# A change to a kernel

A Trainium2 kernel in Tile for eight cores. Each change is traced through the code before it is run; then its result is given, and at the end why.

## The inputs

From the reference program:

~~~python
D_MODEL = 2048
BATCH = 1
SEQ = 1024
DEPTH = 1
DEC_BATCH = 1
DEC_SEQ = 512
PAST_LEN = 128
N_META = 16
MIX_WIDTH = D_MODEL
F_GROUPS = 4
F_GROUP_DIM = 128
F_WIDTH = F_GROUPS * F_GROUP_DIM
MLA_HEADS = 8
Q_LORA = 768
KV_LORA = 512
QK_NOPE = 128
QK_ROPE = 64
V_HEAD = 128
MLA_WIDTH = MLA_HEADS * V_HEAD
ROPE_THETA = 10000.0
DIFF_HEADS = 4
DIFF_QK = 64
DIFF_V = 2 * DIFF_QK
DIFF_WIDTH = DIFF_HEADS * DIFF_V
REL_BUCKETS = 32
REL_MAX_DIST = 128
Q_BLOCK = 128
NORM_EPS = 1e-6
IN_SIZES = [F_WIDTH, Q_LORA, KV_LORA, QK_ROPE,
            DIFF_HEADS * 2 * DIFF_QK, DIFF_HEADS * 2 * DIFF_QK, DIFF_WIDTH, MIX_WIDTH]
IN_WIDTH = sum(IN_SIZES)
IN_SPLITS = [int(v) for v in np.cumsum(IN_SIZES[:-1])]
kernel_name = 'hybrid_fnet_mla_diffattn_encoder'
_drawn_inputs = setup_float32
def setup_float32(seed: int = 0) -> dict:
    key = jax.random.key(0)
    ks = jax.random.split(key, 20)
    nrm = jax.random.normal
    f32 = jnp.float32
    return {
        'x_prompt': nrm(ks[0], (BATCH, SEQ, D_MODEL), f32),
        'x_sample': nrm(ks[1], (DEC_BATCH, DEC_SEQ, D_MODEL), f32),
        'meta_tokens': nrm(ks[2], (N_META, D_MODEL), f32),
        'rel_bias': 0.1 * nrm(ks[3], (REL_BUCKETS, DIFF_HEADS), f32),
        'final_norm': 1.0 + 0.01 * nrm(ks[4], (D_MODEL,), f32),
        'norm_w': 1.0 + 0.01 * nrm(ks[5], (DEPTH, D_MODEL), f32),
        'w_in': nrm(ks[6], (DEPTH, D_MODEL, IN_WIDTH), f32) * D_MODEL ** -0.5,
        'w_fmix': nrm(ks[7], (DEPTH, F_GROUPS, F_GROUP_DIM, F_GROUP_DIM), f32) * F_GROUP_DIM ** -0.5,
        'q_norm': 1.0 + 0.01 * nrm(ks[8], (DEPTH, Q_LORA), f32),
        'w_uq': nrm(ks[9], (DEPTH, Q_LORA, MLA_HEADS * (QK_NOPE + QK_ROPE)), f32) * Q_LORA ** -0.5,
        'kv_norm': 1.0 + 0.01 * nrm(ks[10], (DEPTH, KV_LORA), f32),
        'w_ukv': nrm(ks[11], (DEPTH, KV_LORA, MLA_HEADS * (QK_NOPE + V_HEAD)), f32) * KV_LORA ** -0.5,
        'lam_q1': 0.1 * nrm(ks[12], (DEPTH, DIFF_QK), f32),
        'lam_k1': 0.1 * nrm(ks[13], (DEPTH, DIFF_QK), f32),
        'lam_q2': 0.1 * nrm(ks[14], (DEPTH, DIFF_QK), f32),
        'lam_k2': 0.1 * nrm(ks[15], (DEPTH, DIFF_QK), f32),
        'diff_norm': 1.0 + 0.01 * nrm(ks[16], (DEPTH, DIFF_V), f32),
        'w_o': nrm(ks[17], (DEPTH, MIX_WIDTH, D_MODEL), f32) * MIX_WIDTH ** -0.5,
    }
def setup_float32(seed=0):
    import zlib
    import numpy as np
    out = dict(_drawn_inputs(seed))
    spreads = {}
    factors = {'rel_bias': 12.562,
     'final_norm': 187.014,
     'norm_w': 8.0,
     'q_norm': 28.314,
     'kv_norm': 30.299,
     'lam_q1': 3.529,
     'lam_q2': 200.0,
     'diff_norm': 200.0}
    for name, (base, spread) in spreads.items():
        noise = np.random.default_rng([zlib.crc32(name.encode()), seed]).standard_normal(out[name].shape)
        drawn = base * np.exp(spread * noise) if base else spread * noise
        out[name] = __import__('jax').numpy.asarray(drawn.astype(out[name].dtype))
    for name, factor in factors.items():
        out[name] = (out[name] * factor).astype(out[name].dtype)
    return out
def setup_inputs():
    return {k: jnp.asarray(v).astype(jnp.bfloat16) for k, v in setup_float32(0).items()}
~~~

## The kernel

This version passes the check below. Parts that the changes do not touch are left out, as marked.

~~~python
import numpy as np
import concourse.bass as bass
import concourse.tile as tile
from concourse import mybir
BF = mybir.dt.bfloat16
F16 = mybir.dt.float16
F32 = mybir.dt.float32
I32 = mybir.dt.int32
ACT = mybir.ActivationFunctionType
OP = mybir.AluOpType
AX = mybir.AxisListType
GROUPS = [list(range(8))]
C8 = ("core_a", "core_b", "hbm")
NP_, NS_ = 1040, 528
OFF = 1100
FLEN = 2304
QSCALE = 1.0 / np.sqrt(192.0)
def input_shard_spec():
    return {
        "x_prompt": (None, C8, None),
        "x_sample": (None, C8, None),
        "w_uq": (None, None, C8),
        "w_ukv": (None, None, C8),
        "rel_bias": (None, ("core_a", "core_b")),
        "w_fmix": (None, ("core_a", "core_b"), None, None),
    }
def _bucket(rel):
    n = np.abs(rel)
    large = 8 + sum((n >= t).astype(np.int64) for t in (12, 16, 23, 32, 46, 64, 91))
    return (rel > 0) * 16 + np.where(n < 8, n, large)
def _rope(pos):
    inv = np.float32(10000.0) ** (-np.arange(0, 64, 2, dtype=np.float32) / np.float32(64))
    ang = (pos.astype(np.float32)[:, None] * inv[None, :]).astype(np.float32)
    c, s = np.cos(ang).T, np.sin(ang).T
    return np.concatenate([c, c, -s, s], 0)
def _seq_table(n, nt, tiles):
    t = np.arange(1, nt + 1)
    pos = np.concatenate([np.arange(16, n), np.arange(16)])
    ang = 2 * np.pi * ((pos[:, None] * t[None, :]) % n) / n
    sc = 0.5 / np.sqrt(n)
    out = np.zeros((2, tiles * 128, nt), np.float32)
    out[0, :n] = np.cos(ang) * sc
    out[1, :n] = -np.sin(ang) * sc
    return out.reshape(2 * tiles, 128, nt).astype(np.float16)
def _consts():
    k = {}
# ... lines 47 to 63 left out
    for r in range(8):
        pos = np.concatenate([16 + 64 * r + np.arange(64), np.arange(16), 16 + 128 * r + np.arange(128)])
        own.append(_rope(pos))
    k["ropeown"] = np.stack(own).astype(np.float16)
    rel = np.arange(FLEN) - OFF
# ... lines 69 to 75 left out
    k["coef"] = cf
    return k
def kernel(tc, ins, outs):
    nc = tc.nc
    V, S, PE, G = nc.vector, nc.scalar, nc.tensor, nc.gpsimd
    pid = nc.sync.partition_id()
    par = pid % 2
    C = {n: nc.inline_tensor(a, name="c_" + n) for n, a in _consts().items()}
    w_in = ins["w_in"][0].rearrange("(k p) c -> p k c", p=128)
    frow = nc.dram_tensor("frow_scratch", [1, FLEN], F16)
    with tc.sbuf_pool(name="sb", bufs=1) as sb, tc.psum_pool(name="ps", bufs=2) as ps, tc.manual_schedule():
        cur = {}
        def at(base):
            cur["o"] = base
        def T(name, shape, dt, bufs=1, tag=None, offset=None):
            size = int(np.prod(shape[1:])) * {BF: 2, F16: 2, F32: 4, I32: 4}[dt]
            size = (size + 31) // 32 * 32
            o = cur["o"] if offset is None else offset
            t = sb.tile(shape, dt, name=name, offset=o, bufs=bufs, **({"tag": tag} if tag else {}))
            if offset is None:
                cur["o"] = o + size * bufs
            return t
        def pS(dt=F32):
            return ps.tile([128, 1024], F32, name="pS", tag="S")
        def pT(dt=F32):
            return ps.tile([128, 512 if dt == F32 else 1024], dt, name="pT" + str(dt)[-3:], tag="T")
        def pA(dt=F32):
            return ps.tile([128, 512 if dt == F32 else 1024], dt, name="pA" + str(dt)[-3:], tag="A")
        def dep(ins, on):
            tc.add_manual_dep(ins.ins, on.ins.name, mybir.DependencyInfo(mybir.DependencyClass.Sync, mybir.DependencyReason.DATA))
# ... lines 106 to 110 left out
        NJ = [64, 64, 32, 32]
        rcvmd = [T(f"rcvmd{i}", [128, 8, 2, NJ[i]], BF) for i in range(4)]
        WOWN = cur["o"]
        wv = T("wv", [128, 16, 130], BF)
        wqk = T("wqk", [128, 16, 128], BF)
        wu = T("wu", [128, 16, 128], BF)
        wgm = T("wgm", [128, 16, 128], BF)
        wgfd = T("wgfd", [128, 16, 128], BF)
        RA = cur["o"]
        PERS = RA + 65536
        at(PERS)
        ident = T("ident", [128, 128], F16)
        dup = T("dup", [128, 128], F16)
        rev = T("rev", [128, 128], F16)
        identb = T("identb", [128, 128], BF)
        onesb = T("onesb", [128, 128], BF)
        pairM = T("pairM", [128, 128], F32)
        coef = T("coef", [128, 4], F32)
        lamt = T("lamt", [128, 4], F32)
        gN = T("gN", [128, 16], F32)
        gC = T("gC", [128, 10], F32)
        gD = T("gD", [128, 1], F32)
        graw = T("graw", [128, 32], BF)
        ropeO = T("ropeO", [128, 208], F16)
        cM = T("cM", [128, 11, 16], F16)
        qk = [T(f"qk{c}", [128, 512], F16) for c in range(3)]
        kdS = T("kdS", [128, 528], F16)
        kdP = T("kdP", [128, 1040], F16)
        vdS = T("vdS", [128, 4, 128], F16)
        vdP = T("vdP", [128, 8, 128], F16)
        vdM = T("vdM", [128, 128], F16)
        gm = [T(f"gm{c}", [128, 512], BF) for c in range(3)]
        krS = T("krS", [128, 8, 64], F16)
        krP = T("krP", [128, 8, 128], F16)
        fgsrc = T("fgsrc", [128, 8, 3, 2, 64], BF)
        TBP = T("TBP", [128, 1872], BF)
        TBS0 = cur["o"]
        TBS = T("TBS", [128, 912], BF)
        NSM = 32
        small = T("small", [128, 4], F32, bufs=NSM, tag="small")
        assert cur["o"] <= 212800, cur["o"]
        nsm = [0]
        def sm():
            nsm[0] += 1
            return sb.tile([128, 4], F32, name=f"sm{nsm[0]}", tag="small", bufs=NSM, offset=cur_small)
        cur_small = cur["o"] - NSM * 32
        at(RA)
        xa = T("xa", [80, 2048], BF)
# ... lines 159 to 161 left out
        CSQ = cur["o"]
        csq = T("csq", [128, 10, 208], BF)
        cvar = T("cvar", [128, 2, 208], F32)
        cS = T("cS", [128, 11, 64], F16)
        cP = T("cP", [128, 11, 128], F16)
        NWC = 6
        WCOFF = cur["o"]
# ... lines 169 to 174 left out
        wf = T("wf", [128, 128], BF)
        assert cur["o"] <= PERS, cur["o"] - PERS
        ohoff = WOWN - 3 * 2048
        oh = T("oh", [32, FLEN], F16, offset=ohoff)
        rb = T("rb", [32, 1], BF, offset=ohoff + 2 * FLEN)
        HP = T("HP", [128, 1872], F16, offset=ohoff)
        HS = T("HS", [128, 912], F16, offset=ohoff + 3744)
        diag = [T(f"diag{i}", [128, 128], F16, offset=WCOFF - 4224 - 1664 - 4160 - 8320 + 4096 + 256 * i) for i in range(2)]
        nc.sync.dma_start(out=xa[0:64, :], in_=ins["x_sample"][0])
        nc.scalar.dma_start(out=xa[64:80, :], in_=ins["meta_tokens"][:, :])
        nc.sync.dma_start(out=xb[:, :], in_=ins["x_prompt"][0])
        nc.scalar.dma_start(out=ident[:], in_=C["ident"][:])
        nc.scalar.dma_start(out=graw[:, 0:16], in_=ins["norm_w"][0].rearrange("(k p) -> p k", p=128))
        wc = []
        SY = nc.sync
        def load_wc(k):
            t = sb.tile([128, 1408], BF, name=f"wc{k}", tag="wc", bufs=NWC, offset=WCOFF)
            d = nc.sync.dma_start(out=t[:, 0:1344], in_=w_in[:, k, 512:1856])
            wc.append(t)
            return d
        for k in range(4):
            load_wc(k)
        nc.sync.dma_start(out=oh[:], in_=C["onehot"][:])
        nc.sync.dma_start(out=rb[:], in_=ins["rel_bias"][:, :])
        nc.sync.dma_start(out=rev[:], in_=C["rev"][:])
        nc.sync.dma_start(out=wqk[:, :, 0:64], in_=w_in[:, :, bass.ds(pid * 64 + 1856, 64)])
        nc.sync.dma_start(out=wqk[:, :, 64:128], in_=w_in[:, :, bass.ds(pid * 64 + 2368, 64)])
        def rsqrt_pool(v, tmp, outy):
            yi = tmp.bitcast(I32)
            G.tensor_scalar(yi, v.bitcast(I32), -0.5, 1597463007.0, OP.mult, OP.add)
            for it in range(2):
                G.tensor_tensor(outy, tmp, tmp, OP.mult)
                G.tensor_tensor(outy, outy, v, OP.mult)
                G.tensor_scalar(outy, outy, -0.5, 1.5, OP.mult, OP.add)
                G.tensor_tensor(tmp, tmp, outy, OP.mult)
            return tmp
        def rsqrt(v, tmp, outy):
            yi = tmp.bitcast(I32)
            V.tensor_scalar(yi, v.bitcast(I32), -0.5, 1597463007.0, OP.mult, OP.add)
            y = tmp
            for it in range(2):
                V.tensor_tensor(outy, y, y, OP.mult)
                V.scalar_tensor_tensor(outy, outy, -0.5, v, OP.mult, OP.mult)
                V.scalar_tensor_tensor(y, outy, 1.5, y, OP.add, OP.mult)
            return y
        sq, vv, t1, t2 = sm(), sm(), sm(), sm()
        V.memset(sq[:], 1.0)
        for x, np_, o in ((xa, 80, 0), (xb, 128, 2)):
            S.activation(xj1[0:np_, :], x[:, 0:1024], ACT.Square, accum_out=sq[0:np_, o:o + 1])
            V.tensor_tensor_reduce(out=xj2[0:np_, :], in0=x[:, 1024:2048], in1=x[:, 1024:2048], scale=1.0, scalar=0.0, op0=OP.mult, op1=OP.add, accum_out=sq[0:np_, o + 1:o + 2])
        V.tensor_reduce(vv[:, 0:2], sq[:].rearrange("p (a b) -> p a b", a=2), AX.X, OP.add)
        V.tensor_scalar(vv[:, 0:2], vv[:, 0:2], 1.0 / 2048, 1e-6, OP.mult, OP.add)
        rs = rsqrt(vv[:, 0:2], t1[:, 0:2], t2[:, 0:2])
        for i in range(2):
            V.tensor_scalar(diag[i][:], ident[:], rs[:, i:i + 1], None, OP.mult)
        V.tensor_copy(gN[:], graw[:, 0:16])
        last_ev = None
        for x, np_, lo, dg in ((xa, 80, 0, diag[0]), (xb, 128, 80, diag[1])):
            for q in range(4):
                p = pA()
                pv = p[:, 0:4 * np_].rearrange("p (k t) -> p k t", k=4)
                for kk in range(4):
                    k = q * 4 + kk
                    PE.matmul(pv[:, kk, :], x[:, k * 128:(k + 1) * 128], dg[0:np_, 0:np_], start=True, stop=True)
                if q % 2 == 0:
                    gb = gN[:, q * 4:q * 4 + 4].unsqueeze(2).to_broadcast([128, 4, np_])
                    V.tensor_tensor(hown[:, q * 4:q * 4 + 4, lo:lo + np_], pv, gb, OP.mult)
                else:
                    for kk in range(4):
                        k = q * 4 + kk
                        last_ev = S.activation(hown[:, k, lo:lo + np_], pv[:, kk, :], ACT.Copy, scale=gN[:, k:k + 1])
        def kcopy(k, E_):
            E_.tensor_copy(wc[k][:, 1344:1376], wc[k][:, 1312:1344])
            E_.tensor_copy(wc[k][:, 1376:1408], wc[k][:, 1280:1312])
# ... lines 249 to 260 left out
        def gather(cc, i, out, in_, pat="R p k f -> S p R k f"):
            inc = cc.remote_dma_broadcast_einops(out, in_, remote_sem=cc.sems[i], repeat=pat)
            tr = cc.last_trigger
            cc.wait_inc(cc.sems[i], inc, acquire=[out])
            return tr
        def a2a(cc, i, out, in_, pat):
            inc = cc.remote_dma_broadcast_einops(out, in_, remote_sem=cc.sems[i], rearrange=pat)
            cc.wait_inc(cc.sems[i], inc, acquire=[out])
        def gather2(i, out, lo):
            tr, inc = [], 0
            for z in range(2):
                ks = slice(z * 8, z * 8 + 8)
                inc += cc.remote_dma_broadcast_einops(out[:, :, ks, :], hown[:, ks, lo:lo + 64], remote_sem=cc.sems[i], repeat="R p k f -> S p R k f")
                tr.append(cc.last_trigger)
            cc.wait_inc(cc.sems[i], inc, acquire=[out])
            return tr[0]
        gather2(0, hall[0][:], 0)
        dep(gather2(1, hall[1][:], 80), lwu)
# ... lines 279 to 298 left out
        G.tensor_copy(identb[:], ident[:])
        G.memset(kdS[64:128, :], 0.0)
        G.memset(kdP[64:128, :], 0.0)
        G.memset(vdM[:], 0.0)
        frt = frow[:].tensor
        def bias1():
            for n in range(5):
                w = min(512, FLEN - n * 512)
                p = pA()
                PE.matmul(p[0:1, 0:w], rb[:], oh[:, n * 512:n * 512 + w], start=True, stop=True)
                S.copy(oh[0:1, n * 512:n * 512 + w], p[0:1, 0:w])
            nc.sync.dma_start(out=frow[:], in_=oh[0:1, :])
            for tl, wd, w0, st in ((HP, 1872, 848, 128), (HS, 912, 400, 64)):
                for hf in range(2):
                    nc.sync.dma_start(out=tl[hf * 64:(hf + 1) * 64, :], in_=bass.AP(frt, OFF - w0 - 63 - st * hf, [[1, 64], [1, wd]]))
        def table(dst, src, rv, a, b, copy):
            p = pS()
            for n in range(a, b, 512):
                w = min(512, b - n)
                PE.matmul(p[:, n - a:n - a + w], rv[:], src[:, n:n + w], start=True, stop=True)
            copy(dst[:, a:b], p[:, 0:b - a])
        banks = []
        s0, s1 = pS(), pS()
        t0, t1_ = pT(), pT()
        for tl in (s0[:, 0:512], s0[:, 512:1024], s1[:, 0:512], s1[:, 512:1024], t0[:, :], t1_[:, :]):
            banks.append(tl)
        def cslot(j):
            b = banks[j // 2]
            return b[:, (j % 2) * 208:(j % 2) * 208 + 208]
        def cstep(k):
            if k >= 4:
                kcopy(k, G)
            for j in range(11):
                PE.matmul(cslot(j), wc[k][:, j * 128:(j + 1) * 128], hown[:, k, :],
                          start=(k == 0 and j % 2 == 0), stop=(k == 15), skip_group_check=True)
        th_off = RA
        nat = lambda c: slice(None) if c == 0 else slice((c - 1) * 64, c * 64)
        def gate(p, out, views):
            t = sb.tile([128, 512], F32, name="th_", tag="th", bufs=2, offset=th_off)
            S.activation(t[:], p[:, :], ACT.Tanh, scale=0.5)
            for o_, i_ in views:
                V.scalar_tensor_tensor(o_(out), i_(t[:]), 1.0, i_(p[:, :]), OP.add, OP.mult)
        def col(w, c):
            p = pA()
            for k in range(16):
                PE.matmul(p[:, :], w[:, k, :], hall[c][:, :, k, :], start=(k == 0), stop=(k == 15))
            return p
        def r8(a):
            return a.rearrange("p (r j) -> p r j", r=8)
        def qviews(c):
            if c < 2:
                return [(lambda a: a, lambda a: a)]
            return [(lambda a, h=h: a[:, h * 256:(h + 1) * 256].rearrange("p (r j) -> p r j", r=8),
                     lambda a, h=h: a.rearrange("p (r j) -> p r j", r=8)[:, :, h * 32:(h + 1) * 32]) for h in range(2)]
        def col_qk(c, p=None):
            p = p or col(wqk, c)
            for o_, i_ in qviews(c):
                S.activation(o_(qk[c][:]), i_(p[:, :]), ACT.Copy, scale=0.125)
            kd = kdS if c == 0 else kdP
            V.tensor_copy(r8(kd[0:64, 16:])[:, :, nat(c)], r8(p[64:128, :]))
        ropeoff = 16384
        uS = T("uS", [128, 256], F16, offset=RA + 4096)
        uP = T("uP", [128, 512], F16, offset=RA + 4608)
        uM = T("uM", [64, 16], F16, offset=RA + 5632)
        u64 = T("u64", [128, 16], F32, offset=RA + 5664)
        wuF = wu[:].bitcast(F16)
        def fold_u():
            V.scalar_tensor_tensor(wuF[:, :, 1:64], wu[:, :, 127:64:-1], coef[:, 2:3], wu[:, :, 1:64], OP.mult, OP.add)
            V.tensor_copy(wuF[:, :, 0:1], wu[:, :, 0:1])
        def r4(a):
            return a.rearrange("p (r j) -> p r j", r=4)
        def col_u(c):
            p = pA()
            for k in range(16):
                for h in range(2):
                    PE.matmul(p[h * 64:(h + 1) * 64, 0:256], wuF[:, k, 0:64], hall[c][:, 4 * h:4 * h + 4, k, :], start=(k == 0), stop=(k == 15))
            S.copy(r4((uS if c == 0 else uP)[:])[:, :, nat(c)], r4(p[:, 0:256]))
        def col_gm(c):
            gate(col(wgm, c), gm[c][:], qviews(c))
        def col_gfd(c):
            gate(col(wgfd, c), fgsrc[:, :, c, 1, :], [(lambda a: a, r8)])
        for k in range(4):
            cstep(k)
# ... lines 382 to 398 left out
        krp = T("krp", [128, 208], F16, offset=RA + 7232)
        V.tensor_tensor(krp[:], cslot(10), ropeO[:], OP.mult)
        for j in range(10):
            V.tensor_scalar(craw[:, j, :], cslot(j), gC[:, j:j + 1], None, OP.mult)
            S.activation(csq[:, j, :], cslot(j), ACT.Square)
        col_qk(2, p2)
        col_u(2)
        S.copy(wv[:, :, 128:129], wu[:, :, 64:65])
        pa = pT()
        PE.matmul(pa[:, 0:208], dup[:], krp[:], start=True, stop=True)
        S.copy(cS[:, 10, :], pa[:, 0:64])
        S.copy(cM[:, 10, :], pa[:, 64:80])
        S.copy(cP[:, 10, :], pa[:, 80:208])
        pa = pT()
        for j in range(6):
            PE.matmul(pa[:, 0:208], onesb[:], csq[:, j, :], start=(j == 0), stop=(j == 5))
        for j in range(6, 10):
            PE.matmul(pa[:, 208:416], onesb[:], csq[:, j, :], start=(j == 6), stop=(j == 9))
        V.tensor_scalar(cvar[:, 0, :], pa[:, 0:208], 1.0 / 768, 1e-6, OP.mult, OP.add)
        V.tensor_scalar(cvar[:, 1, :], pa[:, 208:416], 1.0 / 512, 1e-6, OP.mult, OP.add)
        cr1 = T("cr1", [128, 2, 208], F32, offset=CSQ)
        cr2 = T("cr2", [128, 2, 208], F32, offset=CSQ + 2048)
        y = rsqrt(cvar[:, :, 0:80], cr1[:, :, 0:80], cr2[:, :, 0:80])
        for lo, hi, dst in ((0, 64, cS), (64, 80, cM)):
            for (j0, j1, z) in ((0, 6, 0), (6, 10, 1)):
                rb_ = cr1[:, z, lo:hi].unsqueeze(1).to_broadcast([128, j1 - j0, hi - lo])
                V.tensor_tensor(dst[:, j0:j1, :], craw[:, j0:j1, lo:hi], rb_, OP.mult)
        gather(cc, 2 + 1, callS[:], cS[:])
        rsqrt(cvar[:, :, 80:208], cr1[:, :, 80:208], cr2[:, :, 80:208])
        for (j0, j1, z) in ((0, 6, 0), (6, 10, 1)):
            rb_ = cr1[:, z, 80:208].unsqueeze(1).to_broadcast([128, j1 - j0, 128])
            V.tensor_tensor(cP[:, j0:j1, :], craw[:, j0:j1, 80:208], rb_, OP.mult)
        gather(cc, 3 + 1, callP[:], cP[:])
        at(WCOFF)
        xfS = T("xfS", [128, 4, 128], F16)
        xfP = T("xfP", [128, 8, 128], F16)
        amat = T("amat", [128, 128], F16)
        a64b = T("a64b", [128, 128], F16)
        xfM = T("xfM", [128, 128], F16)
        wq = T("wq", [128, 6, 256], BF)
        wkv = T("wkv", [128, 4, 256], BF)
        yfP = T("yfP", [128, 512], BF)
        yfQ = T("yfQ", [128, 1024], BF)
        ropeT = T("ropeT", [128, 1024], F16)
        nc.sync.dma_start(out=ropeT[:], in_=C["rope"][:])
        lq = T("lq", [128, 4, 64], BF)
        lpr = T("lpr", [128, 64], F32)
        assert cur["o"] <= WCOFF + NWC * 2816, cur["o"]
        for i, n in enumerate(("lam_q1", "lam_k1", "lam_q2", "lam_k2")):
            a = ins[n][:]
            nc.sync.dma_start(out=lq[:, i, :], in_=bass.AP(a.tensor, 0, [[0, 128], [1, 64]]))
        nc.sync.dma_start(out=wkv[:], in_=ins["w_ukv"][0].rearrange("(k p) c -> p k c", p=128))
        nc.sync.dma_start(out=wq[:, :, 0:192], in_=ins["w_uq"][0].rearrange("(k p) c -> p k c", p=128))
        pm = pA()
        G.memset(xfM[:], 0.0)
        for k in range(16):
            PE.matmul(pm[:, 0:16], wqk[:, k, :], hown[:, k, 64:80], start=(k == 0), stop=(k == 15))
        for k in range(16):
            PE.matmul(pm[0:64, 16:32], wuF[:, k, 0:64], hown[:, k, 64:80], start=(k == 0), stop=(k == 15))
        for k in range(16):
            PE.matmul(pm[0:16, 128:257], hown[:, k, 64:80], wv[:, k, 0:129], start=(k == 0), stop=(k == 15))
        V.tensor_copy(kdS[0:64, 0:16], pm[64:128, 0:16])
        V.tensor_copy(kdP[0:64, 0:16], pm[64:128, 0:16])
        V.tensor_copy(uM[:], pm[0:64, 16:32])
        V.tensor_copy(vdM[0:16, :], pm[0:16, 128:256])
        V.tensor_copy(u64[0:16, 12:13], pm[0:16, 256:257])
        col_gm(2)
        col_gfd(2)
        def vd_tiles(dst, slot, lts):
            p = pT()
            for t, (a0, r0, a1, r1) in enumerate(lts):
                for k in range(16):
                    PE.matmul(p[0:64, t * 129:(t + 1) * 129], a0[:, r0, k, :], wv[:, k, 0:129], start=(k == 0), stop=(k == 15))
                    PE.matmul(p[64:128, t * 129:(t + 1) * 129], a1[:, r1, k, :], wv[:, k, 0:129], start=(k == 0), stop=(k == 15))
            pv = p[:, 0:258].rearrange("p (a b) -> p a b", a=2)
            S.copy(dst, pv[:, :, 0:128])
            V.tensor_copy(u64[:, slot:slot + 2].unsqueeze(2), pv[:, :, 128:129])
        def vd_P(n):
            vd_tiles(vdP[:, 2 * n:2 * n + 2, :], 4 + 2 * n, [(hall[1], t, hall[2], t) for t in (2 * n, 2 * n + 1)])
        p = pT()
        for z in range(2):
            PE.matmul(p[:, z * 128:(z + 1) * 128], dmat[:, z * 128:(z + 1) * 128], wf[:], start=True, stop=True)
        S.copy(amat[:], p[:, 0:128])
        S.copy(a64b[:], p[:, 128:256])
        sgn = coef[:, 2:3]
        def outer(dst, np_, slot, n):
            G.tensor_tensor(dst, u64[0:np_, slot:slot + n].unsqueeze(2).to_broadcast([np_, n, 128]), a64b[0:np_, :].unsqueeze(1).to_broadcast([np_, n, 128]), OP.mult)
        def fx(a):
            p = pS()
            hs = slice(a * 64, (a + 1) * 64)
            flat = lambda x: x.rearrange("p a b -> p (a b)")
            outer(xfS[:, 2 * a:2 * a + 2, :], 128, 2 * a, 2)
            if a == 0:
                outer(xfM[0:16, :].unsqueeze(1), 16, 12, 1)
            outer(xfP[:, 4 * a:4 * a + 4, :], 128, 4 + 4 * a, 4)
            for t in range(2):
                PE.matmul(p[:, t * 128:(t + 1) * 128], uS[hs, t * 128:(t + 1) * 128], amat[hs, :], start=True, stop=True)
            if a == 0:
                PE.matmul(p[0:16, 256:384], uM[:], amat[hs, :], start=True, stop=True)
            for t in range(4):
                PE.matmul(p[:, 512 + t * 128:512 + (t + 1) * 128], uP[hs, t * 128:(t + 1) * 128], amat[hs, :], start=True, stop=True)
            xs = flat(xfS[:, 2 * a:2 * a + 2, :])
            V.tensor_tensor(xs, p[:, 0:256], xs, OP.add)
            if a == 0:
                V.tensor_tensor(xfM[0:16, :], p[0:16, 256:384], xfM[0:16, :], OP.add)
            xp = flat(xfP[:, 4 * a:4 * a + 4, :])
            V.tensor_tensor(xp, p[:, 512:1024], xp, OP.add)
        def seq_S():
            p = pT()
            for t in range(5):
                PE.matmul(p[:, 0:264], xfS[:, t, :] if t < 4 else xfM[:], tabS[:, t, :], start=(t == 0), stop=(t == 4))
            S.copy(yfP[:, 0:249], p[:, 15:264])
            V.tensor_scalar(yfP[:, 249:512], p[:, 262::-1], sgn, None, OP.mult)
            G.tensor_copy(fgsrc[:, :, 0, 0, :], r8(yfP[:, 0:512]))
        def seq_P():
            p = pS()
            for t in range(9):
                lt = xfP[:, t, :] if t < 8 else xfM[:]
                PE.matmul(p[:, 0:512], lt, tabP[:, t, 0:512], start=(t == 0), stop=(t == 8))
                PE.matmul(p[:, 512:520], lt, tabP[:, t, 512:520], start=(t == 0), stop=(t == 8))
            S.copy(yfQ[:, 0:505], p[:, 15:520])
            V.tensor_scalar(yfQ[:, 505:1024], p[:, 518::-1], sgn, None, OP.mult)
            G.tensor_copy(fgsrc[:, :, 1:3, 0, :], yfQ[:].rearrange("p (r c j) -> p r c j", r=8, c=2))
            a2a(cc, 5, rcvfg[:].rearrange("p r c k j -> p r (c k j)"), fgsrc[:].rearrange("p r c k j -> p r (c k j)"), "R p S f -> S p R f")
        wo_d = ins["w_o"][0].rearrange("(k p) c -> p k c", p=128)
        for i in range(2):
            V.tensor_tensor_reduce(out=lpr[:], in0=lq[:, 2 * i, :], in1=lq[:, 2 * i + 1, :], scale=1.0, scalar=0.0, op0=OP.mult, op1=OP.add, accum_out=lamt[:, i:i + 1])
        S.activation(lamt[:, 0:2], lamt[:, 0:2], ACT.Exp)
        V.tensor_tensor(lamt[:, 2:3], lamt[:, 0:1], lamt[:, 1:2], OP.subtract)
        V.tensor_scalar(lamt[:, 2:3], lamt[:, 2:3], 0.2, None, OP.add)
        V.scalar_tensor_tensor(lamt[:, 3:4], lamt[:, 2:3], coef[:, 1:2], coef[:, 0:1], OP.mult, OP.add)
        def load_wo(z):
            w_ = T("wo_a" if z == 0 else "wo_b", [128, 8, 2048], BF, offset=RA + 32768 * z)
            for k in range(0, 8, 2):
                nc.sync.dma_start(out=w_[:, k:k + 2, :], in_=wo_d[:, 8 * z + k:8 * z + k + 2, :])
            wo.append(w_)
        wo = []
        def vd_S(h):
            vd_tiles(vdS[:, 2 * h:2 * h + 2, :], 2 * h, [(hall[0], 2 * t, hall[0], 2 * t + 1) for t in (2 * h, 2 * h + 1)])
        table(TBP, HP, rev, 0, 1024, S.copy)
        vd_S(0)
        table(TBP, HP, rev, 1024, 1872, V.tensor_copy)
        table(TBS, HS, rev, 0, 912, S.copy)
        vd_S(1)
        vd_P(0)
        vd_P(1)
        HH = T("HH", [128, 1584], F16, offset=ohoff)
# ... lines 546 to 558 left out
        TBH = T("TBH", [128, 1584], BF)
        assert cur["o"] <= 16384
        G.memset(vM[:], 0.0)
        G.tensor_copy(wq[:, :, 192:224], wq[:, :, 160:192])
        G.tensor_copy(wq[:, :, 224:256], wq[:, :, 128:160])
        def meta_kv():
            p = pA()
            for k in range(4):
                PE.matmul(p[:, 0:16], wkv[:, k, 0:128], cM[:, 6 + k, :], start=(k == 0), stop=(k == 3))
            S.copy(knM[:], p[:, 0:16])
            p = pA()
            for k in range(4):
                PE.matmul(p[0:16, 0:128], cM[:, 6 + k, :], wkv[:, k, 128:256], start=(k == 0), stop=(k == 3))
            S.copy(vM[0:16, :], p[0:16, 0:128])
        def q_up(c, part):
            mv = lambda k: callS[:, :, k, :] if c == 0 else callP[:, :, k, nat(c)]
            p = pT()
            if part == 0:
# ... lines 577 to 589 left out
        def kS_up():
            p = pT()
            for k in range(4):
                PE.matmul(p[:, :], wkv[:, k, 0:128], callS[:, :, 6 + k, :], start=(k == 0), stop=(k == 3))
            V.tensor_copy(knS[:], p[:, :])
            G.tensor_copy(krS[:], callS[:, :, 10, :])
        def vS_up():
            p = pT()
            for t in range(4):
                for k in range(4):
                    for e in range(2):
                        PE.matmul(p[e * 64:(e + 1) * 64, t * 128:(t + 1) * 128], callS[:, 2 * t + e, 6 + k, :], wkv[:, k, 128:256], start=(k == 0), stop=(k == 3))
            V.tensor_copy(vS[:].rearrange("p a b -> p (a b)"), p[:, :])
        def kP_up(n):
            p = pT()
            for k in range(4):
                PE.matmul(p[:, :], wkv[:, k, 0:128], callP[:, 4 * n:4 * n + 4, 6 + k, :], start=(k == 0), stop=(k == 3))
            S.copy(knP[:, n * 512:(n + 1) * 512], p[:, :])
        def vP_up(h):
            p = pT()
            for t in range(4):
                for k in range(4):
                    PE.matmul(p[:, t * 128:(t + 1) * 128], callP[:, 4 * h + t, 6 + k, :], wkv[:, k, 128:256], start=(k == 0), stop=(k == 3))
            V.tensor_copy(vP[:, 4 * h:4 * h + 4, :].rearrange("p a b -> p (a b)"), p[:, :])
        def pb_zero():
            for b in Pb:
                G.memset(b[:, 1040:1152], 0.0)
        def krP_up():
            G.tensor_copy(krP[:], callP[:, :, 10, :])
# ... lines 619 to 628 left out
        SMO = cur["o"]
# ... lines 630 to 649 left out
        LATE = DS2 + 1024
# ... lines 651 to 661 left out
        def wb(ch, i):
            return 400 - 128 * i if ch == 0 else 848 - 256 * i if ch == 1 else 624 - 64 - 32 * (ch - 2) - 512 * i
        TBs = [TBS, TBP, TBH, TBH]
        def qsl(ch, i):
            o = 256 * (ch - 2) if ch >= 2 else 0
            return min(ch, 2), slice(o + i * 128, o + (i + 1) * 128)
        MO = [0, 512, 1024, 1280]
        def attend_meta(ch):
            SEQ = ch == 0
# ... lines 671 to 680 left out
            smm = sb.tile([128, ni, 16], F32, name=f"smm{ch}", offset=SMO + MO[ch])
            smd = sb.tile([128, ni, 16], F32, name=f"smd{ch}", offset=SMO + MO[ch] + 64 * ni)
# ... lines 683 to 693 left out
        for ch in range(4):
            for i in range(NJ[ch] // 16):
                for kind in range(2):
# ... lines 697 to 700 left out
                    u.nt = u.nx // 128
                    units.append(u)
        def st_scores(u):
            nx, ch = u.nx, u.ch
# ... lines 705 to 708 left out
            P_ = u.P = (PbS if u.SEQ else Pb)[u.n % 3]
# ... lines 710 to 718 left out
            else:
                for n in range(nx // 512):
                    ks = slice(16 + n * 512, 16 + (n + 1) * 512)
                    PE.matmul(p[:, n * 512:(n + 1) * 512], qk[c][:, qs], kdS[:, ks] if u.SEQ else kdP[:, ks], start=True, stop=True)
                sx = ssb[(u.n // 2) % 2]
                TB = TBs[ch]
                V.tensor_tensor_reduce(out=sx[:, 0:nx], in0=p[:, 0:nx], in1=TB[:, wb(ch, u.i):wb(ch, u.i) + nx], scale=1.0, scalar=-3.0e38, op0=OP.add, op1=OP.max, accum_out=mx[:, 0:1])
                src = sx[:, 0:nx]
            V.tensor_scalar(nm[:, 0:1], mx[:, 0:1], mmet[:, u.i:u.i + 1], -1.0, OP.max, OP.mult)
# ... lines 728 to 730 left out
        def st_tr(u):
            PT = u.PT = PTt[u.n % 2]
# ... lines 733 to 738 left out
            if nt + 1 > 5:
                pt = pT(F16)
                for t in range(5, 9):
                    PE.transpose(pt[:, (t - 5) * 128:(t - 4) * 128], u.P[:, t * 128:(t + 1) * 128], ident[:])
                S.copy(PT[:, 5:9, :].rearrange("p a b -> p (a b)"), pt[:, 0:512])
            u.rl = rl = sm()
            V.tensor_scalar(u.ls[:, 2:3], u.ls[:, 0:1], u.ls[:, 1:2], 2.0 if u.kind == 0 else 1.0, OP.add, OP.mult)
            V.reciprocal(rl[:, 0:1], u.ls[:, 2:3])
        def st_av(u):
            po = pA()
            if u.kind == 0:
                vx, vm = (vS if u.SEQ else vP), vM
            else:
                vx, vm = (vdS if u.SEQ else vdP), vdM
            for t in range(u.nt + 1):
                PE.matmul(po[:, 0:128], u.PT[:, t, :], vx[:, t, :] if t < u.nt else vm[:], start=(t == 0), stop=(t == u.nt))
            u.osb = osb = sb.tile([128, 128], BF, name=f"osb{u.kind}", tag="osb", bufs=3, offset=SMO + 1536)
            S.activation(osb[:], po[:, 0:128], ACT.Copy, scale=u.rl[:, 0:1])
        def st_out(u):
            pt2 = pA(BF)
            PE.transpose(pt2[:, 0:128], u.osb[:], identb[:])
            rr = 128 // NJ[u.ch]
            dst = mdsrc[u.ch][:, rr * u.i:rr * (u.i + 1), u.kind, :]
            pv = pt2[:, 0:128].rearrange("p (r j) -> p r j", r=rr)
            c, qs = qsl(u.ch, u.i)
            if u.kind == 0:
                u.last = V.tensor_tensor(dst, pv, gm[c][:, qs].rearrange("p (r j) -> p r j", r=rr), OP.mult)
            else:
                u.last = S.activation(dst, pv, ACT.Copy, scale=lamt[:, 3:4])
# ... lines 768 to 772 left out
        pair4 = T("pair4", [128, 128], F32)
        assert cur["o"] <= 82944
        xr = [xres, T("xr1", [128, 1024], BF, offset=PBS0), T("xr2", [128, 512], BF, offset=PBS0 + 2048), T("xr3", [128, 512], BF, offset=XRES0)]
        ogs = [og, og, T("og2", [128, 512], BF, offset=TBS0), T("og3", [128, 512], BF, offset=XRES0 + 1024)]
        zts = [zt, zt, T("zt2", [128, 512], F32, offset=ZT0), T("zt3", [128, 512], F32, offset=ZT0 + 2048)]
        def load_gf():
            for hf in range(2):
                nc.sync.dma_start(out=gfn[hf * 64:(hf + 1) * 64, :], in_=bass.AP(fnap.tensor, hf * 1024, [[0, 64], [1, 1024]]))
            for g in range(4):
                nc.sync.dma_start(out=gfn4[g * 32:(g + 1) * 32, :], in_=bass.AP(fnap.tensor, g * 512, [[0, 32], [1, 512]]))
            nc.sync.dma_start(out=pair4[:], in_=C["pair4"][:])
        def load_x(ch):
            nj = NJ[ch]
            w = 16 * nj
            src = ins["x_sample"][0] if ch == 0 else ins["x_prompt"][0, 0:64] if ch == 1 else ins["x_prompt"][0, 32 * ch:32 * ch + 32]
            for g in range(128 // nj):
                nc.sync.dma_start(out=xr[ch][g * nj:(g + 1) * nj, :], in_=src[:, g * w:(g + 1) * w])
        def pj_fnet(ch):
            dsum = T(f"dsum{ch}", [128, 4, 64], F32, offset=DS2)
            G.tensor_tensor(dsum[:], rcvfg[:, 0::2, ch, 0, :], rcvfg[:, 1::2, ch, 0, :], OP.add)
            G.tensor_tensor(ykf[0:64, ch, :, :], dsum[0:64], rcvfg[0:64, 0::2, ch, 1, :], OP.mult)
            G.tensor_tensor(ykf[64:128, ch, :, :], dsum[64:128], rcvfg[64:128, 1::2, ch, 1, :], OP.mult)
        def fgv(ch, kk):
            return rcvfg[:, :, ch, kk, :] if ch < 2 else rcvfg[:, :, 2, kk, 32 * (ch - 2):32 * (ch - 1)]
        def small4(nm, ch, base):
            return T(f"{nm}{ch}", [128, 4, NJ[ch]], F32, offset=base)
        def pj_prep(ch):
            rm = rcvmd[ch]
            nj = NJ[ch]
            ds2 = pj[ch] = sb.tile([128, 4, nj], F32, name=f"ds2_{ch}", offset=DS2 + (512 if ch == 3 else 0))
            steps.append(lambda: V.tensor_tensor(ds2[:], rm[:, 0::2, 1, :], rm[:, 1::2, 1, :], OP.add))
            steps.append(lambda: V.tensor_tensor(dsq[:, :, 64 - nj:64], ds2[:], ds2[:], OP.mult))
        def pj_norm(ch):
            ds2 = pj[ch]
            nj = NJ[ch]
            n = 4 * nj
            pq = pA()
            PE.matmul(pq[:, 0:n].rearrange("p (a b) -> p a b", a=4), onesb[:], dsq[:, :, 64 - nj:64], start=True, stop=True)
            o = 128 if ch == 3 else 0
            dv_, d1_, d2_ = (t_[:, o:o + n] for t_ in (dv, dt1, dt2))
            d2 = ds2[:].rearrange("p a b -> p (a b)")
            V.tensor_scalar(dv_, pq[:, 0:n], 1.0 / 128, 1e-5, OP.mult, OP.add)
            yi = d1_.bitcast(I32)
            steps.append(lambda: V.tensor_scalar(yi, dv_.bitcast(I32), -0.5, 1597463007.0, OP.mult, OP.add))
            for it in range(2):
                steps.append(lambda: V.tensor_tensor(d2_, d1_, d1_, OP.mult))
                steps.append(lambda: V.scalar_tensor_tensor(d2_, d2_, -0.5, dv_, OP.mult, OP.mult))
                steps.append(lambda: V.scalar_tensor_tensor(d1_, d2_, 1.5, d1_, OP.add, OP.mult))
            steps.append(lambda: V.scalar_tensor_tensor(d2, d2, gD[:, 0:1], d1_, OP.mult, OP.mult))
            ykd = pj[ch, "yk"] = T(f"ykd{ch}", [128, 4, nj], BF, offset=YK0 + (256 if ch == 3 else 0))
            g = fgv(ch, 1)
            steps.append(lambda: V.tensor_tensor(ykd[0:64], ds2[0:64], g[0:64, 1::2, :], OP.mult))
            steps.append(lambda: V.tensor_tensor(ykd[64:128], ds2[64:128], g[64:128, 0::2, :], OP.mult))
        steps = []
        def step(n=1):
            for _ in range(n):
                if steps:
                    steps.pop(0)()
        def pj_mm(ch, ks):
            rm = rcvmd[ch]
            nj = NJ[ch]
            w = 16 * nj
            if ks[0] == 0:
                pj[ch, "p"] = pS() if nj == 64 else pT()
            p = pj[ch, "p"]
            for k in ks:
# ... lines 839 to 844 left out
                wt = wo[k // 8][:, k % 8, :]
                for n in range(w // 512):
                    for g in range(128 // nj):
                        PE.matmul(p[g * nj:(g + 1) * nj, n * 512:(n + 1) * 512], lt, wt[:, g * w + n * 512:g * w + (n + 1) * 512],
                                  start=(k == 0), stop=(k == 15), **({"tile_position": (0, g * nj)} if nj == 32 else {}))
        def pj_zt(ch):
            p = pj[ch, "p"]
            ss = pj[ch, "ss"] = T(f"ss{ch}", [128, 4], F32, offset=DSUM0 + 32 * ch)
            for n in range(NJ[ch] // 32):
                sl = slice(n * 512, (n + 1) * 512)
                V.tensor_tensor(zts[ch][:, sl], p[:, sl], xr[ch][:, sl], OP.add)
                S.activation(ogs[ch][:, sl], zts[ch][:, sl], ACT.Square, accum_out=ss[:, n:n + 1])
        def pj_fin(ch):
            ss = pj[ch, "ss"]
            v1, a1, a2 = (T(f"fin{ch}{x}", [128, 4], F32, offset=DSUM0 + 128 + 96 * ch + 32 * x) for x in range(3))
            pq = pA()
            m = NJ[ch] // 32
            PE.matmul(pq[:, 0:m], (pairM if ch < 2 else pair4)[:], ss[:, 0:m], start=True, stop=True)
            if ch == 3:
                V.tensor_scalar(v1[:, 0:1], pq[:, 0:1], 1.0 / 2048, 1e-6, OP.mult, OP.add)
                rz = rsqrt(v1[:, 0:1], a1[:, 0:1], a2[:, 0:1])
            else:
                S.copy(v1[:, 2:2 + m], pq[:, 0:m])
                if m == 2:
                    G.tensor_tensor(v1[:, 2:3], v1[:, 2:3], v1[:, 3:4], OP.add)
                G.tensor_scalar(v1[:, 0:1], v1[:, 2:3], 1.0 / 2048, 1e-6, OP.mult, OP.add)
                rz = rsqrt_pool(v1[:, 0:1], a1[:, 0:1], a2[:, 0:1])
            pj[ch, "rz"] = rz
        def pj_og(ch):
            V.scalar_tensor_tensor(ogs[ch][:], zts[ch][:], pj[ch, "rz"], (gfn if ch < 2 else gfn4)[:], OP.mult, OP.mult)
        def pj_send(ch, sem):
            gather(cc, sem, ogall[ch][:], ogs[ch][:], "R p f -> S p R f")
        def pj_store(ch, after=None):
            nj = NJ[ch]
            w = 16 * nj
            for g in range(128 // nj):
                src = ogall[ch][g * nj:(g + 1) * nj, :, :]
                if ch == 0:
                    dst = outs[1][0].rearrange("(r j) d -> j r d", r=8)
                elif ch == 1:
                    dst = outs[0][0].rearrange("(r c j) d -> c j r d", r=8, c=2)[0]
                else:
                    dst = outs[0][0].rearrange("(r c j) d -> c j r d", r=8, c=4)[ch]
                d = nc.sync.dma_start(out=dst[:, :, g * w:(g + 1) * w], in_=src)
                if after is not None:
                    dep(d, after)
        MDP = "R p S k f -> S p R k f"
        b2 = None
        N = len(units)
        plan = {}
        def enter_b2():
            nonlocal b2, cc
            b1.__exit__(None, None, None)
            b2 = tc.collective(replica_groups=GROUPS, shared_outs=[r[:] for r in rcvmd] + [ogall[0][:], ogall[1][:]], sems=6)
            cc = b2.__enter__()
        def at_iter(n, f, *a):
            plan.setdefault(n, []).append(lambda: f(*a))
        early = {}
        def filler(n, f, *a):
            early.setdefault(n, []).append(lambda: f(*a))
        filler(0, kP_up, 0)
        filler(0, kP_up, 1)
# ... lines 907 to 930 left out
        for ch in range(3):
# ... lines 932 to 1004 left out
~~~

## The check

Each version is built for the chip and then run in the instruction-level simulator with its race detector on. The run must end, and the outputs must be finite and agree with the reference within bounds. A version can fail by a data race, a semaphore race, a deadlock, NaN or inf, wrong values, a read of memory that it has not written, or a refusal by the build. The simulator fills memory that was never written with NaN and refuses most reads of bytes that still belong to an earlier tile. Tile gives a tile its slot at its first write; tiles of one tag take their slots in the order in which the code first writes them, while other ready work may be reordered; a deadlock over slots is found when the kernel is built.

## Change 1, to the kernel above

~~~diff
--- before.py
+++ after.py
@@ -127,6 +127,7 @@
         pairM = T("pairM", [128, 128], F32)
         coef = T("coef", [128, 4], F32)
         lamt = T("lamt", [128, 4], F32)
+        mh = T("mh", [128, 4], F32)
         gN = T("gN", [128, 16], F32)
         gC = T("gC", [128, 10], F32)
         gD = T("gD", [128, 1], F32)
@@ -199,23 +200,13 @@
         nc.sync.dma_start(out=rev[:], in_=C["rev"][:])
         nc.sync.dma_start(out=wqk[:, :, 0:64], in_=w_in[:, :, bass.ds(pid * 64 + 1856, 64)])
         nc.sync.dma_start(out=wqk[:, :, 64:128], in_=w_in[:, :, bass.ds(pid * 64 + 2368, 64)])
-        def rsqrt_pool(v, tmp, outy):
-            yi = tmp.bitcast(I32)
-            G.tensor_scalar(yi, v.bitcast(I32), -0.5, 1597463007.0, OP.mult, OP.add)
-            for it in range(2):
-                G.tensor_tensor(outy, tmp, tmp, OP.mult)
-                G.tensor_tensor(outy, outy, v, OP.mult)
-                G.tensor_scalar(outy, outy, -0.5, 1.5, OP.mult, OP.add)
-                G.tensor_tensor(tmp, tmp, outy, OP.mult)
-            return tmp
-        def rsqrt(v, tmp, outy):
-            yi = tmp.bitcast(I32)
-            V.tensor_scalar(yi, v.bitcast(I32), -0.5, 1597463007.0, OP.mult, OP.add)
-            y = tmp
-            for it in range(2):
-                V.tensor_tensor(outy, y, y, OP.mult)
-                V.scalar_tensor_tensor(outy, outy, -0.5, v, OP.mult, OP.mult)
-                V.scalar_tensor_tensor(y, outy, 1.5, y, OP.add, OP.mult)
+        G.memset(mh[:], -0.5)
+        def mhalf(y):
+            a = mh[:, 0:1]
+            return a.unsqueeze(2).to_broadcast(list(y.shape)) if len(y.shape) == 3 else a.to_broadcast(list(y.shape))
+        def rsqrt(v, y, sc, eps):
+            G.tensor_scalar(y, v, sc, eps, OP.mult, OP.add)
+            G.tensor_tensor(y, y, mhalf(y), OP.pow)
             return y
         sq, vv, t1, t2 = sm(), sm(), sm(), sm()
         V.memset(sq[:], 1.0)
@@ -223,8 +214,7 @@
             S.activation(xj1[0:np_, :], x[:, 0:1024], ACT.Square, accum_out=sq[0:np_, o:o + 1])
             V.tensor_tensor_reduce(out=xj2[0:np_, :], in0=x[:, 1024:2048], in1=x[:, 1024:2048], scale=1.0, scalar=0.0, op0=OP.mult, op1=OP.add, accum_out=sq[0:np_, o + 1:o + 2])
         V.tensor_reduce(vv[:, 0:2], sq[:].rearrange("p (a b) -> p a b", a=2), AX.X, OP.add)
-        V.tensor_scalar(vv[:, 0:2], vv[:, 0:2], 1.0 / 2048, 1e-6, OP.mult, OP.add)
-        rs = rsqrt(vv[:, 0:2], t1[:, 0:2], t2[:, 0:2])
+        rs = rsqrt(vv[:, 0:2], t1[:, 0:2], 1.0 / 2048, 1e-6)
         for i in range(2):
             V.tensor_scalar(diag[i][:], ident[:], rs[:, i:i + 1], None, OP.mult)
         V.tensor_copy(gN[:], graw[:, 0:16])
@@ -414,17 +404,17 @@
             PE.matmul(pa[:, 0:208], onesb[:], csq[:, j, :], start=(j == 0), stop=(j == 5))
         for j in range(6, 10):
             PE.matmul(pa[:, 208:416], onesb[:], csq[:, j, :], start=(j == 6), stop=(j == 9))
-        V.tensor_scalar(cvar[:, 0, :], pa[:, 0:208], 1.0 / 768, 1e-6, OP.mult, OP.add)
-        V.tensor_scalar(cvar[:, 1, :], pa[:, 208:416], 1.0 / 512, 1e-6, OP.mult, OP.add)
         cr1 = T("cr1", [128, 2, 208], F32, offset=CSQ)
         cr2 = T("cr2", [128, 2, 208], F32, offset=CSQ + 2048)
-        y = rsqrt(cvar[:, :, 0:80], cr1[:, :, 0:80], cr2[:, :, 0:80])
+        V.tensor_scalar(cr1[:, 0, :], pa[:, 0:208], 1.0 / 768, 1e-6, OP.mult, OP.add)
+        V.tensor_scalar(cr1[:, 1, :], pa[:, 208:416], 1.0 / 512, 1e-6, OP.mult, OP.add)
+        G.tensor_tensor(cr1[:, :, 0:80], cr1[:, :, 0:80], mhalf(cr1[:, :, 0:80]), OP.pow)
+        G.tensor_tensor(cr1[:, :, 80:208], cr1[:, :, 80:208], mhalf(cr1[:, :, 80:208]), OP.pow)
         for lo, hi, dst in ((0, 64, cS), (64, 80, cM)):
             for (j0, j1, z) in ((0, 6, 0), (6, 10, 1)):
                 rb_ = cr1[:, z, lo:hi].unsqueeze(1).to_broadcast([128, j1 - j0, hi - lo])
                 V.tensor_tensor(dst[:, j0:j1, :], craw[:, j0:j1, lo:hi], rb_, OP.mult)
         gather(cc, 2 + 1, callS[:], cS[:])
-        rsqrt(cvar[:, :, 80:208], cr1[:, :, 80:208], cr2[:, :, 80:208])
         for (j0, j1, z) in ((0, 6, 0), (6, 10, 1)):
             rb_ = cr1[:, z, 80:208].unsqueeze(1).to_broadcast([128, j1 - j0, 128])
             V.tensor_tensor(cP[:, j0:j1, :], craw[:, j0:j1, 80:208], rb_, OP.mult)
@@ -457,11 +447,11 @@
             PE.matmul(pm[0:64, 16:32], wuF[:, k, 0:64], hown[:, k, 64:80], start=(k == 0), stop=(k == 15))
         for k in range(16):
             PE.matmul(pm[0:16, 128:257], hown[:, k, 64:80], wv[:, k, 0:129], start=(k == 0), stop=(k == 15))
-        V.tensor_copy(kdS[0:64, 0:16], pm[64:128, 0:16])
-        V.tensor_copy(kdP[0:64, 0:16], pm[64:128, 0:16])
-        V.tensor_copy(uM[:], pm[0:64, 16:32])
-        V.tensor_copy(vdM[0:16, :], pm[0:16, 128:256])
-        V.tensor_copy(u64[0:16, 12:13], pm[0:16, 256:257])
+        S.copy(kdS[0:64, 0:16], pm[64:128, 0:16])
+        S.copy(kdP[0:64, 0:16], pm[64:128, 0:16])
+        S.copy(uM[:], pm[0:64, 16:32])
+        S.copy(vdM[0:16, :], pm[0:16, 128:256])
+        S.copy(u64[0:16, 12:13], pm[0:16, 256:257])
         col_gm(2)
         col_gfd(2)
         def vd_tiles(dst, slot, lts):
@@ -811,13 +801,8 @@
             o = 128 if ch == 3 else 0
             dv_, d1_, d2_ = (t_[:, o:o + n] for t_ in (dv, dt1, dt2))
             d2 = ds2[:].rearrange("p a b -> p (a b)")
-            V.tensor_scalar(dv_, pq[:, 0:n], 1.0 / 128, 1e-5, OP.mult, OP.add)
-            yi = d1_.bitcast(I32)
-            steps.append(lambda: V.tensor_scalar(yi, dv_.bitcast(I32), -0.5, 1597463007.0, OP.mult, OP.add))
-            for it in range(2):
-                steps.append(lambda: V.tensor_tensor(d2_, d1_, d1_, OP.mult))
-                steps.append(lambda: V.scalar_tensor_tensor(d2_, d2_, -0.5, dv_, OP.mult, OP.mult))
-                steps.append(lambda: V.scalar_tensor_tensor(d1_, d2_, 1.5, d1_, OP.add, OP.mult))
+            V.tensor_scalar(d1_, pq[:, 0:n], 1.0 / 128, 1e-5, OP.mult, OP.add)
+            G.tensor_tensor(d1_, d1_, mhalf(d1_), OP.pow)
             steps.append(lambda: V.scalar_tensor_tensor(d2, d2, gD[:, 0:1], d1_, OP.mult, OP.mult))
             ykd = pj[ch, "yk"] = T(f"ykd{ch}", [128, 4, nj], BF, offset=YK0 + (256 if ch == 3 else 0))
             g = fgv(ch, 1)
@@ -860,15 +845,10 @@
             pq = pA()
             m = NJ[ch] // 32
             PE.matmul(pq[:, 0:m], (pairM if ch < 2 else pair4)[:], ss[:, 0:m], start=True, stop=True)
-            if ch == 3:
-                V.tensor_scalar(v1[:, 0:1], pq[:, 0:1], 1.0 / 2048, 1e-6, OP.mult, OP.add)
-                rz = rsqrt(v1[:, 0:1], a1[:, 0:1], a2[:, 0:1])
-            else:
-                S.copy(v1[:, 2:2 + m], pq[:, 0:m])
-                if m == 2:
-                    G.tensor_tensor(v1[:, 2:3], v1[:, 2:3], v1[:, 3:4], OP.add)
-                G.tensor_scalar(v1[:, 0:1], v1[:, 2:3], 1.0 / 2048, 1e-6, OP.mult, OP.add)
-                rz = rsqrt_pool(v1[:, 0:1], a1[:, 0:1], a2[:, 0:1])
+            S.copy(v1[:, 2:2 + m], pq[:, 0:m])
+            if m == 2:
+                G.tensor_tensor(v1[:, 2:3], v1[:, 2:3], v1[:, 3:4], OP.add)
+            rz = rsqrt(v1[:, 2:3], a1[:, 0:1], 1.0 / 2048, 1e-6)
             pj[ch, "rz"] = rz
         def pj_og(ch):
             V.scalar_tensor_tensor(ogs[ch][:], zts[ch][:], pj[ch, "rz"], (gfn if ch < 2 else gfn4)[:], OP.mult, OP.mult)
~~~

### Trace

1. The hunks in order.
 - Adds `mh`, [128,4] F32, in the persistent area between `lamt` and `gN`.
 - Deletes `rsqrt_pool` and the Vector `rsqrt`. Adds `G.memset(mh[:], -0.5)`, `mhalf`, and a Pool `rsqrt(v, y, sc, eps)` built on `OP.pow`.
 - Row norms: the Vector scale goes, and Pool scales `vv` into `t1`. `t2` is left unused.
 - Compressed norms: scale goes from PSUM `pa` straight into `cr1`, then two Pool pows in place. `cvar` and `cr2` fall out of use.
 - Five evacuations of `pm` move from Vector to Scalar.
 - `pj_norm`: scale goes directly into `d1_`, a Pool pow follows at once, and seven queued steps disappear.
 - `pj_fin`: all chunks take the Scalar-then-Pool path, and `a2` is unused.

2. Space: does `mh` still fit under `cur["o"] <= 212800`? Its 16 bytes round to 32.
 - The old persistent block: five 256-byte matrices 1280, `pairM` 512, `coef` and `lamt` 64, `gN` 64, `gC` 64, `gD` 32, `graw` 64, giving 2080.
 - `ropeO` 416, `cM` 352, `qk` 3072, `kdS` 1056, `kdP` 2080, `vdS` 1024, `vdP` 2048, `vdM` 256, `gm` 3072, giving 15456.
 - `krS` 1024, `krP` 2048, `fgsrc` 6144, `TBP` 3744, `TBS` 1824, `small` 1024, giving 31264.
 - `wv` to `wgfd` take 4160 + 4·4096 = 20544, `rcvmd` takes 6144, and RA takes 65536. The printed part is 123488.
 - The start of `rcvmd` is set in left-out lines. The shapes used imply three `hall` at 16384, `callS` 11264, `callP` 22528 and `rcvfg` 6144, which is 89088. If those are all, the old total is 212576 and the new one 212608, leaving 192 bytes. This base is inferred, so the fit is likely rather than proved.

3. Does the 32-byte shift break a fixed offset? `TBS0` and `cur_small` are taken from `cur["o"]` and move along. The `diag`, `ohoff`, `CSQ` and `WCOFF` offsets are relative to RA or WOWN, which lie below the insertion. No printed late tile names an address in the small-constant block, and left-out placements are not guessed.

4. `mh` contents: who writes before the first read? `G.memset(mh[:], -0.5)` covers all columns before the first `rsqrt`, and `mhalf` reads column 0.
 - Shapes: `t1[:, 0:2]` gives [128,1] to [128,2]. `cr1[:, :, 0:80]` gives [128,1,1] to [128,2,80]. `a1[:, 0:1]` gives [128,1], and `d1_` gives [128,256] or [128,128]. Every shape agrees with its partner.

5. Are the Pool operands legal? `vv`, `t1`, `cr1`, `mh`, `d1_`, `v1` and `a1` are SBUF F32. PSUM `pa` is read by Vector, and `pq` by Vector in `pj_norm` and by Scalar in `pj_fin`, so the ban on Pool touching PSUM holds. The Trainium skill does not say whether Pool accepts pow, so some risk of refusal stays.
 - Consecutive Pool instructions are no barrier between Q7 cores, says the Trainium skill's GPSIMD page. Here scale, pow and add all keep the same partitions, so each core reads only what it wrote. Tile's tracked dependencies cover the rest.

6. Row norms: `sq` is set to 1.0, then columns 0 to 3 are filled for 80 or 128 partitions. `vv[:, 0:2]` is written on all partitions by the reduce. Pool gives `t1 = vv/2048 + 1e-6`, which is positive, then power -0.5. That is the same quantity as before, and `diag` reads `rs = t1`. The unwritten `t2` takes no slot, since a slot comes with the first write.

7. `cr1` overlays `csq` (CSQ, 4160 bytes; `cr1` is 1664). Can the scale write `cr1` while PE still reads `csq`? All ten matmuls on `csq` precede the first `cr1` write in program order, and the write must wait for `csq` to be released. That needs only PE work already issued, so no cycle.
 - Values: z=0 over 768 from six slots, z=1 over 512 from four, each plus 1e-6. The first pow takes columns 0:80 and the second 80:208, disjoint and complete. Readers use 0:64, 64:80 and 80:208, all after the pows. `cvar` has no remaining printed reader, nor has `cr2`.
 - `pa` bank: group two's start at column 208 clears bits after group one has finished, so no partial sum is lost.

8. `pm` copies on Scalar: the outputs `kdS`, `kdP`, `uM`, `vdM` and `u64` are in SBUF, so the 4-byte PSUM write rule is not met. The move from partitions 64:128 to 0:64 keeps 64 lanes with starts at quadrant boundaries. The Trainium skill does not restrict this shift on Scalar.
 - Could tag A, with two buffers, lock? After `pm`, `col_gm(2)` takes the other buffer and `col_gfd(2)` needs `pm` released. The five copies stand on Scalar before either Tanh and wait only for work already issued, PE matmuls and the earlier `G.memset` of `vdM` among it. The queue advances.
 - `G.memset` of `kdS`/`kdP` rows 64:128 and of `vdM` comes earlier in program order; `vdM[0:16]` is overwritten after it.

9. `pj_norm`: is `d1_` overwritten while an older chunk's queued step still has to read it? Chunks 0, 1 and 2 share offset 0, and chunk 3 uses 128.
 - The new immediate write to `d1_` must follow the previous chunk's `d2 * gD * d1_` step. Formerly the immediate write to `dv_` had to follow that chunk's last `dv_` read, two steps earlier, so the requirement is stricter.
 - The matmul in `pj_norm(ch)` reads `dsq`, written by a step from `pj_prep(ch)`. `steps` is first in, first out. If `pj_prep(1)` is called after `pj_norm(0)`, popping its `dsq` step has already popped chunk 0's `gD` step.
 - The reverse call order would queue both `dsq` writes before the later norm. The plan that calls these is left out, so this is not fully closed. Fewer steps per chunk also drain the queue sooner.

10. Is `ds2` intact? `d2_` (in `dt2`) is no longer used. `d2` is the flattened `ds2`, written by the prep step and multiplied by `gD` and `d1_`, as before. Chunk 0: n=256, `d1_` = 0:256. Chunk 2: n=128, 0:128. Chunk 3: 128:256. The Pool pow is issued before the step is queued, and Tile orders the Vector read on it.

11. `pj_fin`: chunks 0 and 1 have m=2, so `v1[:, 2:4]` is written, summed into column 2, then scaled and raised into `a1`. Chunks 2 and 3 have m=1, and column 2 alone is written and read. Chunk 3's tiles end at DSUM0+512 as before. `rz` is a [128,1] F32 pointer scalar for `pj_og`.

12. Can Pool stall across cores? New Pool work depends on local PE, Vector and Scalar results. All cores share one program order, and each printed wait follows that core's own send. Moving arithmetic to Pool adds no dependence on a later send.

13. No printed line gives a certain failure. The riskiest new access is the immediate write of `d1_` in `pj_norm`. It is held by the FIFO of `steps` together with the `dsq` read, provided the unseen plan alternates prep and norm. Lesser risks are pow on Pool and the 32 bytes. The forecast is a pass.

Verdict before the run: it passes the check (chance of passing: 80 in 100).

### Result

The version passed the check.

## Why change 1 passed

A near version deadlocked:

~~~text
concourse.bass_interp.DeadlockException: Deadlock detected!
Tile wo_b_1910 (needed by I-1911, InstDMACopy from kernel.py::523) is waiting for a slot of tag 'offset=148544 bytes=32768 bufs=1 align_bytes=32' of pool 'sb' (bufs=1); live tiles on the bytes of that tag's free slots: mh_188.
If tiles on the same bytes must be live at the same time, give one of them other bytes, for example with offset= or a larger ring window.
Core 0, ins I-1912, InstDMACopy from kernel.py::523 deadlocked waiting for instruction I-1911, InstDMACopy from kernel.py::523 to start in instruction I-1912
[cut]
~~~

From that version to this one:

~~~diff
--- before.py
+++ after.py
@@ -128,4 +128,5 @@
         coef = T("coef", [128, 4], F32)
         lamt = T("lamt", [128, 4], F32)
+        mh = T("mh", [128, 4], F32)
         gN = T("gN", [128, 16], F32)
         gC = T("gC", [128, 10], F32)
@@ -200,5 +201,4 @@
         nc.sync.dma_start(out=wqk[:, :, 0:64], in_=w_in[:, :, bass.ds(pid * 64 + 1856, 64)])
         nc.sync.dma_start(out=wqk[:, :, 64:128], in_=w_in[:, :, bass.ds(pid * 64 + 2368, 64)])
-        mh = T("mh", [128, 4], F32, offset=cur["o"])
         G.memset(mh[:], -0.5)
         def mhalf(y):
~~~

`mh` is written once, by `G.memset(mh[:], -0.5)`, but is read until the last `pj_fin`, so no other tile may need its bytes before then. It could most easily have broken against the late weights: `load_wo` places `wo_b` at `RA + 32768`, 32768 bytes long, so it ends at `RA + 65536`, which is `PERS`. The line `mh = T("mh", [128, 4], F32)` stands after `at(PERS)`, so `mh` lies above that end.

The near version used `offset=cur["o"]` where `cur["o"]` still stood inside the RA area, after `wf` (`assert cur["o"] <= PERS`). The message puts `wo_b` at 148544, so RA is 115776 and PERS is 181312, and it names `mh_188` as live on those bytes. `wo_b` waited for `mh` to be released. The later reads of `mh` in `pj_fin` depend on `ss`, which `pj_zt` computes from the `pj_mm` sums, and those sums read `wo_b` for k from 8 to 15. So `mh` could not be released before `wo_b` was loaded, and the cycle is closed. The rule that a tile waits until the tiles live on its bytes are released comes from the message.

The persistent area pays for it: 181312 + 31264 = 212576 before, 212608 with `mh`, under the asserted 212800. The remaining moves hold: the operands Pool reads are in SBUF, PSUM is read by Vector or Scalar, and each in-place pow precedes its readers.

The trace in hindsight. The forecast was right. Steps 2 and 3 carry it, but only in part: the byte sum was made and RA offsets were placed below `mh`, while the lifetime of `mh` against the late `wo_b` was not examined. The sums 2080, 15456 and 31264 in step 2 recount as running totals, and 212608 leaves 192 bytes. Its inferred base of 89088 is confirmed: 148544 - 32768 = 115776 = 89088 + 6144 + 20544. The result settles the doubts about space, about pow being accepted on Pool by the build, and about the `steps` order in step 9, which rested on left-out calls. Step 3 also left unseen placements open. A run on a chip: not run.

To carry over. When a change adds a constant that is read to the end of the kernel, compare its bytes with every later tile placed by explicit offset, here `wo_b` up to `PERS`, and add up the area it joins.
